# A change to a kernel

A Trainium2 kernel in raw Bass. Each change is traced through the code before it is run; then its result is given, and at the end why.

## The inputs

From the reference program:

~~~python
D_MODEL = 1024
BATCH = 1
SEQ = 512
DEPTH = 1
CHUNK = 64
D_MIX = D_MODEL
SSD_HEADS = 8
SSD_HEAD_DIM = 64
SSD_INNER = SSD_HEADS * SSD_HEAD_DIM
SSD_GROUPS = 2
SSD_STATE = 128
CONV_WIDTH = 4
SSD_CONV_DIM = SSD_INNER + 2 * SSD_GROUPS * SSD_STATE
ATT_HEADS = 8
ATT_HEAD_DIM = 64
ATT_INNER = ATT_HEADS * ATT_HEAD_DIM
Q_BLOCK = 128
N_EXPERT_GROUPS = 4
EXPERTS_PER_GROUP = 4
N_EXPERTS = N_EXPERT_GROUPS * EXPERTS_PER_GROUP
TOP_K = 2
D_FF_EXPERT = 512
DEEPNORM_ALPHA = (2.0 * DEPTH) ** 0.25
DEEPNORM_BETA = (8.0 * DEPTH) ** -0.25
LN_EPS = 1e-5
RMS_EPS = 1e-5
IN_SIZES = (SSD_INNER, SSD_CONV_DIM, SSD_HEADS, ATT_INNER, ATT_INNER, ATT_INNER, ATT_HEADS)
D_IN_PROJ = SSD_INNER + SSD_CONV_DIM + SSD_HEADS + 3 * ATT_INNER + ATT_HEADS
DEPTH_2 = 2
N_MIXERS = 2
N_ATTN_LAYERS = (DEPTH_2 + 1) // 2
N_RWKV_LAYERS = DEPTH_2 // 2
DA_HEADS = 8
DA_HEAD_DIM = D_MODEL // (2 * DA_HEADS)
DA_QBLOCK = 128
RW_HEAD = 64
RW_HEADS = D_MODEL // RW_HEAD
RW_GN_EPS = 64e-5
def setup_inputs(seed=0):
    out = dict(first_inputs(seed))
    for name, value in second_inputs(seed + 1).items():
        if name != "x":
            out[name + "_2"] = value
    return out
def setup_inputs(seed=0):
    import zlib
    import numpy as np
    out = dict(_drawn_inputs(seed))
    spreads = {}
    factors = {'conv_b': 3.993,
     'router_group_b': 5.462,
     'router_expert_b': 5.397,
     'attn_subln_g_2': 6.278,
     'rw_w1_2': 8.0,
     'rw_w2_2': 8.0,
     'rw_a0_2': 5.613,
     'rw_k_k_2': 8.0,
     'rw_k_a_2': 8.0,
     'rw_lnx_g_2': 22.646,
     'rw_lnx_b_2': 23.475,
     'moe_rg_b_2': 6.131,
     'moe_re_b_2': 6.286}
    for name, (base, spread) in spreads.items():
        noise = np.random.default_rng([zlib.crc32(name.encode()), seed]).standard_normal(out[name].shape)
        drawn = base * np.exp(spread * noise) if base else spread * noise
        out[name] = __import__('jax').numpy.asarray(drawn.astype(out[name].dtype))
    for name, factor in factors.items():
        out[name] = (out[name] * factor).astype(out[name].dtype)
    return out
~~~

## The kernel

This version passes the check below. Parts that the changes do not touch are left out, as marked.

~~~python
from contextlib import ExitStack
import numpy as np
import concourse.bass as bass
from concourse import mybir
F32 = mybir.dt.float32
I32 = mybir.dt.int32
U32 = mybir.dt.uint32
ALU = mybir.AluOpType
ACT = mybir.ActivationFunctionType
AX = mybir.AxisListType.X
P = 128
T = 512
D = 1024
NT = T // P
NK = D // P
CH = 512
SLOTS = 6
# ... lines 18 to 24 left out
HEADS = 8
HD = 64
# ... lines 27 to 33 left out
SCALE = HD ** -0.5
# ... lines 35 to 39 left out
DECAY_LORA, AAA_LORA, GATE_LORA = 64, 64, 160
# ... lines 41 to 43 left out
        self.sem = sem
        self.total = 0
    def take(self, n):
        base = self.total
        self.total += n
        return base
class Chain:
    def __init__(self, eng, steps):
        self.eng, self.steps = eng, steps
# ... lines 53 to 56 left out
def build(nc, a, out, stop=None):
    ctx = ExitStack()
    with ctx:
# ... lines 60 to 65 left out
        xt_mem = sb("xt_mem", NK * T)
        xT = xt_mem[:, :].rearrange("p (k t) -> p k t", k=NK)
        arena = sb("arena", 16448)
        rows = sb("rows", 2 * D)
        cst = sb("cst", 8 * P + BLK + 64)
        small = sb("small", 760)
        ps = ctx.enter_context(nc.psum_tensor("ps", [P, 8, 512], F32))
# ... lines 73 to 75 left out
        ident, mask_qk, mask_sq, before, ones, low_ts, low_st, upto_st = (const(n) for n in range(8))
# ... lines 77 to 80 left out
        eps_gn = cols[:, 2:3]
        def view(mem, at, *shape):
            n = int(np.prod(shape))
            v = mem[:, at:at + n]
            if len(shape) == 2:
                return v.rearrange("p (a b) -> p a b", a=shape[0])
            if len(shape) == 3:
                return v.rearrange("p (a b c) -> p a b c", a=shape[0], b=shape[1])
            return v
        def slot(n):
            return ring[:, n * NK * CH:(n + 1) * NK * CH]
        arrived = [signal(f"chunk_arrived{n}") for n in range(SLOTS)]
        arrived_x = [signal(f"third_expert_{kind}_arrived") for kind in ("first_half", "second_half", "down")]
        loaded = signal("params_loaded")
        x_loaded = signal("x_loaded")
        router_in = signal("router_loaded")
        mixer_params = signal("mixer_params_loaded")
        zeroed = signal("xybuf_zeroed")
        consts = signal("consts_ready")
        mm = signal("matmuls_done")
        tr = signal("transposes_done")
        ev = signal("act_evacuated")
        padded = signal("queries_padded")
# ... lines 104 to 115 left out
        act_a = signal("act_a_done")
        act_b = signal("act_b_done")
        dve_a = signal("dve_a_done")
        dve_b = signal("dve_b_done")
        dve_c = signal("dve_c_done")
        w_in = a["w_in"][0]
        stream = []
        mixer_at, moe_at = [], []
# ... lines 124 to 138 left out
        def stream_mixer(sp, first, last):
            for n in range(first, last):
                if n - SLOTS in used:
                    sp.wait_ge(*used[n - SLOTS])
                if stream[n] is not None:
                    load_chunk(sp, n)
                else:
                    l = max(i for i in range(3) if moe_at[i] <= n)
                    load_expert_chunk(sp, l, (n - moe_at[l]) // 3, (n - moe_at[l]) % 3, n)
# ... lines 148 to 151 left out
                def _(pe):
                    for k in range(NK):
                        for j in range(NT):
                            ins = pe.transpose(ps[:, k, j * P:(j + 1) * P], src(j, k), ident)
                        ins.then_inc(tr.sem, 1)
                @block.scalar
                def _(act):
                    for k in range(0, NK, 2):
                        act.wait_ge(tr.sem, t0 + k + 1)
                        act.activation(dst[:, k, :], ps[:, k, :], ACT.Copy)
                @block.vector
                def _(dve):
                    for k in range(1, NK, 2):
                        dve.wait_ge(tr.sem, t0 + k + 1)
                        dve.tensor_copy(dst[:, k, :], ps[:, k, :])
# ... lines 167 to 187 left out
            dve.wait_ge(rows_in[j].sem, n0["rows"][j] + 32)
# ... lines 189 to 239 left out
            def load(dst, src):
                pool.dma_start(dst, src).then_inc(router_in.sem, 16)
# ... lines 242 to 264 left out
                def _(sp):
                    sp.dma_start(x_tok, a["x"][0].rearrange("(j p) d -> p j d", p=P)).then_inc(x_loaded.sem, 16)
                    stream_mixer(sp, 0, 1)
                    sp.wait_ge(x_loaded.sem, l0 + 16)
                @block.scalar
                def _(act):
                    def load(dst, src):
                        act.dma_start(dst, src).then_inc(mixer_params.sem, 16)
# ... lines 273 to 335 left out
                def _(sp):
                    sp.wait_ge(mixer_params.sem, params)
                    stream_mixer(sp, first + 1, first + 12)
                @block.gpsimd
                def _(pool):
                    link = Chain(pool, pool_chain)
                    link(pool.memset(xbc[:, :, 0:CONV_W - 1], 0.0))
                    pool.wait_ge(mixer_params.sem, params)
                    pool.tensor_tensor(bgate, bgate, sign, ALU.mult).then_inc(consts.sem, 1)
# ... lines 345 to 437 left out
                def _(pool):
                    with nc.allow_non_contiguous_dma("one value per partition"):
                        pool.dma_start(coef[0:HEADS, :], a["a_log"][0].unsqueeze(1)).then_inc(loaded.sem, 16)
                    pool.memset(gates[64:P, :], 0.0)
                    pool.dma_start(dskip, a["d_skip"][0].partition_broadcast(P)).then_inc(loaded.sem, 16)
                    pool.wait_ge(loaded.sem, l0 + 32)
                @block.scalar
                def _(act):
                    link = Chain(act, act_chain)
                    act.wait_ge(loaded.sem, l0 + 32)
                    act.activation(coef[0:HEADS, :], coef[0:HEADS, :], ACT.Exp).then_inc(act_a.sem, 1)
                    link(act.activation(tmp, gate_u, ACT.Abs))
                    link(act.activation(tmp, tmp, ACT.Exp, scale=-1.0))
                    act.activation(tmp, tmp, ACT.Ln, bias=one_col[0:64, :]).then_inc(act_a.sem, 1)
                    for j in range(NT):
                        act.wait_ge(tr.sem, t0 + j + 1)
                        act.activation(xs_tok[:, j, :], ps[:, j, :], ACT.Copy).then_inc(act_a.sem, 1)
# ... lines 455 to 508 left out
                def _(pool):
                    pool.dma_start(gnorm, a["ssd_norm_g"][0].partition_broadcast(P)).then_inc(loaded.sem, 16)
# ... lines 511 to 589 left out
        def attention_stage(n_comp, q, k, v, dv_head, put, lam=None, forget=False, heads_out=None):
# ... lines 591 to 593 left out
            DEEP = 8
# ... lines 595 to 624 left out
            with nc.Block() as block:
# ... lines 626 to 629 left out
                    def _(pool):
                        link = Chain(pool, pool_chain)
                        link(pool.memset(queries[0][HD:P, :], 0.0))
                        for h in range(HEADS):
                            if h >= 2:
                                pool.wait_ge(pe_a.sem, m0 + NT * (h - 1))
                            if h == 1:
                                link(pool.memset(queries[1][0:HD, :], 0.0))
                            at = slice(h % 2 * HD, (h % 2 + 1) * HD)
                            pool.tensor_copy(queries[h % 2][at, :], q(h, 0)).then_inc(padded.sem, 1)
                            pool.wait_ge(padded.sem, p0 + h + 1)
                            if h == 1:
                                pool.memset(zeros, 0.0).then_inc(consts.sem, 1)
                    @block.sync
                    def _(sp):
                        sp.wait_ge(consts.sem, z0 + 1)
                        sp.dma_start(xybuf.rearrange("(r p) d -> p r d", p=P),
                                     zeros.unsqueeze(1).to_broadcast([P, xybuf.shape[0] // P, D])).then_inc(zeroed.sem, 16)
                        sp.wait_ge(zeroed.sem, zeroed.take(16) + 16)
                if normed:
                    @block.gpsimd
                    def _(pool):
                        for h in range(HEADS):
                            pool.wait_ge(ev.sem, u0 + NT * (h + 1))
                            if h >= 2:
                                pool.wait_ge(dve_c.sem, d0 + h - 1)
                            oh = o2[:, :, h * P:(h + 1) * P]
                            pool.tensor_tensor(squares[h % 2].rearrange("p (j d) -> p j d", j=NT), oh, oh, ALU.mult).then_inc(padded.sem, 1)
# ... lines 658 to 724 left out
                def _(act):
# ... lines 726 to 742 left out
                    for s in range(STEPS):
                        if s < jobs:
                            for c in range(n_comp):
# ... lines 746 to 748 left out
                                act.activation(prob[s % 2][c][:, 0:width(s)], score(s, c), ACT.Exp,
                                               bias=st[:, s % DEEP, 2 + c:3 + c], scale=SCALE,
# ... lines 751 to 754 left out
                        if 0 <= n < jobs:
# ... lines 756 to 759 left out
                            act.activation(turned[n % 2][:, 0:width(n)], ps[:, 4 + at % 2, 0:width(n)], ACT.Copy,
                                           scale=-1.0 if n_comp == 2 else 1.0).then_inc(act_b.sem, 1)
# ... lines 762 to 769 left out
                def _(dve):
# ... lines 771 to 797 left out
                    def scale_head(h):
                        for b, (start, end) in enumerate(batches):
                            if h == start:
                                of = cols[:, 16 + NT * start:16 + NT * end]
# ... lines 802 to 823 left out
        def project_and_experts(l, alpha, mT, g_src, b_src, g_src_2, b_src_2, last=False):
# ... lines 825 to 829 left out
            def take(*shape, dt=F32):
                v = view(arena, at[0], *shape)
                at[0] += int(np.prod(shape))
                return v.bitcast(dt) if dt != F32 else v
# ... lines 834 to 881 left out
            m0, l0, n0 = mm.take(2 * NT), loaded.take(64), {"stat": stat.take(NT), "sq": sq.take(NT)}
# ... lines 883 to 886 left out
            with nc.Block() as block:
                @block.sync
                def _(sp):
# ... lines 890 to 894 left out
                    def load(e, q, kind):
                        if q == 2:
                            sp.dma_start(third_at[kind], expert_src(l, e, kind)).then_inc(arrived_x[kind].sem, 16)
                        else:
                            load_expert_chunk(sp, l, e, kind, c0 + 3 * q + kind)
# ... lines 900 to 931 left out
                def _(pe):
                    NR_, wr, brow = router_at(l)
                    def turn(j, c):
                        pe.wait_ge(*at_step("rows_added", 2 * j + c + 1))
                        for k in range(4):
                            to = (4 * c + k) * P
# ... lines 938 to 1025 left out
                def _(act):
                    for j in range(NT):
# ... lines 1028 to 1034 left out
                        act.activation(x_tok[:, j, :], x_tok[:, j, :], ACT.Identity, bias=mean_var[:, j, 1:2],
                                       scale=mean_var[:, j, 3:4]).then_inc(steps["normed"].sem, 1)
# ... lines 1037 to 1212 left out
        def last_norm_stage(alpha, w1, w2, slots_i):
            y1, y2 = view(arena, NK * T, NT, D), view(arena, 2 * NK * T, NT, D)
            n0, l0, d0, o0 = tail_bases(), loaded.total, dve_b.take(NT), stored.take(16 * NT)
            with nc.Block() as block:
                @block.sync
                def _(sp):
                    for j in range(NT):
                        sp.wait_ge(dve_b.sem, d0 + j + 1)
                        sp.dma_start(out[0, j * P:(j + 1) * P, :], x_tok[:, j, :]).then_inc(stored.sem, 16)
                    sp.wait_ge(stored.sem, o0 + 16 * NT)
                @block.gpsimd
                def _(pool):
                    gather_rows(pool, y1, y2, slots_i)
                @block.scalar
                def _(act):
                    alpha_rows(act, alpha)
                    for j in range(NT):
                        norm_rows(act, j, n0)
                @block.vector
                def _(dve):
                    link = Chain(dve, dve_chain)
                    def finish(j):
                        dve.wait_ge(ln_done.sem, n0["normed"] + j + 1)
                        gain_rows(dve, link, j).then_inc(dve_b.sem, 1)
                    dve.wait_ge(loaded.sem, l0)
                    for j in range(NT):
                        update_rows(dve, link, j, n0, y1, y2, w1, w2)
                        if j > 0:
                            finish(j - 1)
                    finish(NT - 1)
# ... lines 1243 to 1249 left out
        def norm_qkv_stage(alpha, w1, w2, slots_i):
            first, y1, y2 = after_experts(1)
            jobs = [(c, j) for j in range(NT) for c in range(2)] + [(c, j) for c in range(2, 6) for j in range(4)]
            n0, l0, lam0, d0 = tail_bases(), loaded.total, loaded.take(32), dve_b.take(1)
            m0, e0 = mm.take(24), ev.take(24)
# ... lines 1255 to 1258 left out
            x0, a0 = dve_a.take(1), act_a.take(1)
            with nc.Block() as block:
                @block.sync
                def _(sp):
                    sp.wait_ge(rows_in[0].sem, n0["rows"][0] + 32)
                    load_chunk(sp, first + 3)
                    sp.wait_ge(stat.sem, n0["stat"] + NT)
                    for n in range(first + 4, first + SLOTS):
                        load_chunk(sp, n)
                    stream_mixer(sp, first + SLOTS, first + 12)
                @block.gpsimd
                def _(pool):
                    gather_rows(pool, y1, y2, slots_i)
                    pool.wait_ge(dve_b.sem, d0 + 1)
                    pool.dma_start(lam_rows, a["attn_lambda_2"][0].partition_broadcast(P)).then_inc(loaded.sem, 16)
                    with nc.allow_non_contiguous_dma("one value per partition"):
                        pool.dma_start(subln, a["attn_subln_g_2"][0].unsqueeze(1)).then_inc(loaded.sem, 16)
# ... lines 1276 to 1296 left out
                def _(act):
                    alpha_rows(act, alpha)
                    act.wait_ge(loaded.sem, l0)
                    for j in range(NT):
                        norm_rows(act, j, n0)
                        take_rows(act, j, n0)
                    for n, (c, j) in enumerate(jobs):
                        act.wait_ge(mm.sem, m0 + n + 1)
                        dst = v2[:, j, c * CH:(c + 1) * CH] if c < 2 else (q2, k2)[(c - 2) // 2][:, 4 * (c % 2) + j, :]
                        act.activation(dst, ps[:, n % 8, :], ACT.Copy).then_inc(ev.sem, 1)
                    act.wait_ge(dve_a.sem, x0 + 1)
                    act.activation(sums_of, sums_of, ACT.Exp).then_inc(act_a.sem, 1)
# ... lines 1309 to 1325 left out
        rT = view(arena, 0, NK, T)
        k3 = view(arena, NK * T, NK, T)
        v3 = view(arena, 2 * NK * T, NT, D)
        w2a2 = rows[:, 0:D]
        h_wa = rows[:, D:D + T]
        h_g = rows[:, D + T:D + 2 * T]
        h_g2 = small[0:GATE_LORA - P, 40:40 + T]
# ... lines 1333 to 1336 left out
        def norm_rkv_stage(alpha, w1, w2, slots_i):
# ... lines 1338 to 1342 left out
            lora = slot((first + 3) % SLOTS)
# ... lines 1344 to 1350 left out
            t0, n0, l0, d0 = tr.take(1), tail_bases(), loaded.total, dve_b.take(1)
            m0, e0, p0 = mm.take(28), ev.take(28), mixer_params.take(16 * 11)
            x0, c0 = dve_a.take(NT + 5), consts.take(3)
            for c in range(6):
                used[first + c] = (mm.sem, m0 + (7, 8, 16, 20, 24, 28)[c])
            with nc.Block() as block:
                @block.sync
                def _(sp):
                    def load(dst, src):
                        sp.dma_start(dst, src).then_inc(mixer_params.sem, 16)
# ... lines 1361 to 1380 left out
                def _(pool):
                    link = Chain(pool, pool_chain)
                    pool.memset(param_rows, 0.0).then_inc(consts.sem, 1)
                    gather_rows(pool, y1, y2, slots_i)
                    link(pool.memset(same_head, 0.0))
                    pool.memset(same_head[0:HD, 0:HD], 1.0)
                    pool.memset(same_head[HD:P, HD:P], 1.0).then_inc(consts.sem, 1)
                @block.vector
                def _(dve):
# ... lines 1390 to 1396 left out
                    def mix_tile(j):
                        of = slice(j * P, (j + 1) * P)
# ... lines 1399 to 1422 left out
                def _(pe):
# ... lines 1424 to 1426 left out
                    for n, job in enumerate(jobs):
# ... lines 1428 to 1454 left out
                        ins.then_inc(mm.sem, 1)
                        if n < NT - 1:
                            if n == NT - 2:
                                pe.wait_ge(consts.sem, c0 + 3)
                            turn_rows(pe, n + 1, n0)
                @block.scalar
                def _(act):
                    alpha_rows(act, alpha)
                    act.wait_ge(tr.sem, t0 + 1)
                    act.activation(mu, ps[:, 7, 0:6 * NK].rearrange("p (n k) -> p n k", n=6), ACT.Copy)
                    act.activation(par, ps[:, 7, 6 * NK:(6 + N_PAR) * NK].rearrange("p (n k) -> p n k", n=N_PAR), ACT.Copy)\
                       .then_inc(consts.sem, 1)
                    act.wait_ge(loaded.sem, l0)
                    for j in range(NT):
                        norm_rows(act, j, n0)
                        take_rows(act, j, n0)
                    for n, job in enumerate(jobs):
                        act.wait_ge(mm.sem, m0 + n + 1)
                        bank = ps[:, n % 8, :]
                        if len(job) < 3:
                            dst, src, f = {"w": (h_wa[0:64, :], bank[0:64, :], ACT.Tanh), "a": (h_wa[64:128, :], bank[64:128, :], ACT.Copy),
                                           "g": (h_g, bank, ACT.Sigmoid), "g2": (h_g2, bank[0:GATE_LORA - P, :], ACT.Sigmoid)}[job]
                            act.wait_ge(dve_b.sem, d0 + 1)
                        else:
                            name, c, j = job
# ... lines 1480 to 1485 stand in the diff
            logd, lr, cum, before_d, inv, decay, kk, norm = (view(mem[0], n * T, T) for n in range(8))
            H = RC
            UNITS = 8
            XX = view(mem[1], 0, UNITS, 2 * H)
# ... lines 1490 to 1497 left out
            keep, rkr, RQ = (view(arena, spare + n * T, T) for n in range(3))
            RH = view(arena, spare + 3 * T, UNITS, P)
# ... lines 1500 to 1503 left out
            B_tok, K_tok, V = (view(xt_mem, n * T, NT, P) for n in (4, 5, 6))
            keys = view(xt_mem, 7 * T, T)
# ... lines 1506 to 1513 left out
            PAIRS = ((0, 7), (4, 3), (2, 2), (6, 1))
            READY = (3, 4)
            ROUNDS = RB.bit_length() - 2
# ... lines 1517 to 1523 stand in the diff
            p_s, d_s = signal("wkv_state_product").sem, signal("wkv_state").sem
            chain_v = signal("wkv_dve_chain").sem
            PREPARE_LINKS, TURN_LINKS = 8, 9
            STEPS = NC_R - 2
            class LoopChain:
                def __init__(self, eng, sem, base, turn, n):
                    self.eng, self.sem, self.base, self.turn, self.n, self.at = eng, sem, base, turn, n, 0
                def __call__(self, ins):
                    self.at += 1
                    ins.then_inc(self.sem, 1)
                    self.eng.wait_ge(self.sem, self.turn * self.n + self.base + self.at)
            def rows_of(e):
                return slice(e * HD, (e + 1) * HD)
            def tile_of(mem3, n):
                return mem3[:, bass.ds(n, 1), :].rearrange("p o t -> p (o t)")
            def state(c):
                return NN[:, 0, :] if c == 1 else S[:, c, :]
# ... lines 1541 to 1547 stand in the diff
                        pool.tensor_copy(lora2, w2a2[:, bass.ds(n * P, P)]).then_inc(E["lora2"], 1)
                    def take_v(n):
                        pool.tensor_copy(V, v3[:, :, bass.ds(n * P, P)]).then_inc(E["val"], 1)
                    def start_inverses(n):
                        for g, (u, _) in enumerate(PAIRS):
                            xt = XX[:, u:u + 2, H:2 * H]
# ... lines 1554 to 1559 stand in the diff
                            take_lora2(i + 1)
# ... lines 1561 to 1566 stand in the diff
                            start_inverses(i + 1)
                    link = Chain(pool, pool_chain)
                    link(pool.memset(keep, 1.0))
# ... lines 1570 to 1574 left out
                    for e in range(2):
                        link(pool.memset(low_st_d[e * H:e * H + RB, RB:H], 0.0))
                        link(pool.tensor_copy(eye[rows_of(e), :], ident[rows_of(e), rows_of(e)]))
                    pool.tensor_copy(cols[:, 32:33], one_col).then_inc(consts.sem, 1)
# ... lines 1579 to 1583 left out
                def _(pe):
                    def lora(n):
# ... lines 1586 to 1589 left out
                        ins.then_inc(E["lora"], 1)
# ... lines 1591 to 1597 left out
                    def wide(n):
# ... lines 1599 to 1621 left out
                    def products(jj):
                        for j in (2 * jj, 2 * jj + 1):
                            for n, src in enumerate((B_T, K_T)):
                                for h in range(2):
                                    for e in range(2):
                                        at, to = slice(h * H, (h + 1) * H), (2 * (j % 2) + n) * P
# ... lines 1628 to 1653 left out
                    def turn(i, more):
# ... lines 1655 to 1749 left out
                        ins.then_inc(E["yy"], 1)
# ... lines 1751 to 1760 left out
                def _(act):
                    def sigmoids(n):
                        act.wait_ge(E["lora"], n + 1)
                        act.wait_ge(E["par"], n + 1)
                        act.activation(logd, ps[:, 4, :], ACT.Sigmoid, bias=pcol[:, W0:W0 + 1])
                        act.activation(lr, ps[:, 5, :], ACT.Sigmoid, bias=pcol[:, A0:A0 + 1]).then_inc(E["sig"], 1)
                    def roots(n):
                        act.wait_ge(E["sums"], n + 1)
                        act.activation(heads, ps[:, 4, 0:2 * NT], ACT.Sqrt).then_inc(E["roots"], 1)
                    def exponentials(n):
                        act.wait_ge(E["shift"], n + 1)
# ... lines 1772 to 1777 stand in the diff
                            if r == 0:
                                act.wait_ge(d_akm, i * 4 + READY[half])
                            src, dst = ps[:, half, :].rearrange("p (u c) -> p u c", u=4), XX[:, 4 * half:4 * half + 4, :]
                            if r == ROUNDS - 1:
                                src, dst = src[:, :, 0:H], dst[:, :, 0:H]
                            act.activation(dst, src, ACT.Copy).then_inc(a_sq, 1)
                    def turn(i, more):
                        take_squares(i, 0)
                        if more:
                            sigmoids(i + 1)
                        act.wait_ge(E["turned"], 3 * i + 1)
                        act.activation(RH.rearrange("p (e j) c -> p j e c", e=2)[:, :, :, 0:HD],
                                       ps[:, 6, :].rearrange("p (j e c) -> p j e c", j=NT, e=2), ACT.Copy).then_inc(E["tok"], 1)
# ... lines 1791 to 1798 stand in the diff
                           .then_inc(E["tok"], 1)
                        take_squares(i, 2)
                        act.wait_ge(E["akv"], i + 1)
                        act.activation(RH[:, :, HD:P], ps[:, 7, :].rearrange("p (u c) -> p u c", u=UNITS), ACT.Copy)\
                           .then_inc(E["rh"], 1)
                        take_squares(i, 3)
                        if more:
                            exponentials(i + 1)
                        for n, (bank, dst) in enumerate(((2, QC), (0, Z))):
                            act.wait_ge(E["solves"], 6 * i + 2 * n + 1)
                            act.activation(dst[:, 0:4, :], ps[:, bank, :].rearrange("p (u c) -> p u c", u=4), ACT.Copy)\
                               .then_inc(E["act_half"], 1)
# ... lines 1811 to 1815 left out
                def _(dve):
                    c0 = consts.total + 1
                    def squares(n, link):
# ... lines 1819 to 1851 left out
                    def take_low(n):
                        dve.wait_ge(E["low"], n + 1)
                        dve.tensor_tensor(XX[:, :, 0:H].rearrange("p (e j) c -> p e j c", e=2),
                                          ps[:, 0:2, 0:2 * P].rearrange("p e (j c) -> p e j c", j=NT),
                                          low_ts_d.unsqueeze(1).unsqueeze(1).to_broadcast([P, 2, NT, H]), ALU.mult).then_inc(E["lowm"], 1)
                    def take_products(n, g):
                        u, bank = PAIRS[g]
                        dve.wait_ge(p_akm, n * 4 + g + 1)
                        dve.tensor_tensor(XX[:, u:u + 2, H:2 * H], ps[:, bank, :].rearrange("p (u c) -> p u c", u=2)[:, :, 0:H],
                                          low_st_d.unsqueeze(1).to_broadcast([P, 2, H]), ALU.mult)
                        dve.tensor_tensor(AKM[:, u:u + 2, :, :].rearrange("p u n c -> p (u n c)").rearrange("p (n c) -> p n c", c=P),
                                          ps[:, bank, :].rearrange("p (n c) -> p n c", c=P),
                                          masks.unsqueeze(1).to_broadcast([P, 4, P]), ALU.mult).then_inc(d_low, 1)
                    def add_products(i, r):
                        for half in range(2):
                            t = TT[:, 4 * half:4 * half + 4, :]
# ... lines 1868 to 1882 stand in the diff
                            keys_2(i + 1, link)
                        add_products(i, 2)
                        if more:
                            unit_kk(i + 1, link)
                        add_products(i, 3)
                        for n, (bank, dst) in enumerate(((3, QC), (1, Z))):
                            dve.wait_ge(E["solves"], 6 * i + 2 * n + 2)
                            dve.tensor_copy(dst[:, 4:8, :], ps[:, bank, :].rearrange("p (u c) -> p u c", u=4)).then_inc(E["dve_half"], 1)
                            if more and n == 0:
                                dve.wait_ge(E["tok"], 3 * i + 3)
                                dve.wait_ge(E["rq"], i + 1)
                                operands_1(i + 1, link)
                            if more and n == 1:
                                operands_2(i + 1, link)
                        for half in range(2):
                            dve.wait_ge(E["solves"], 6 * i + 5 + half)
                            dve.wait_ge(E[("act_half", "dve_half")[half]], 2 * i + 1)
                            qc = QC[:, 4 * half:4 * half + 4, :]
                            dve.tensor_tensor(qc, qc, ps[:, 2 + half, :].rearrange("p (u c) -> p u c", u=4), ALU.add)\
                               .then_inc(E["q2c"], 1)
# ... lines 1903 to 1905 left out
                        dve.wait_ge(E["mn"], 2 * i + 1)
# ... lines 1907 to 1913 left out
                        for c in range(2, NC_R):
# ... lines 1915 to 1919 left out
                            if c == 2:
# ... lines 1921 to 1923 left out
                                dve.tensor_tensor(rq, rq, ps[:, 2:4, 0:2 * P].rearrange("p h (j t) -> p h j t", j=NT), ALU.add)\
                                   .then_inc(E["r2c"], 1)
# ... lines 1926 to 1929 left out
                        dve.wait_ge(E["yy"], i + 1)
                        dve.tensor_copy(tile_of(rT, i).rearrange("p (j e v) -> p e j v", j=NT, e=2),
                                        ps[:, 4:6, 0:2 * P].rearrange("p e (j v) -> p e j v", j=NT)).then_inc(E["yc"], 1)
# ... lines 1933 to 1935 left out
                    dve.memset(spot, 0.0).then_inc(E["yc"], 1)
                    dve.wait_ge(consts.sem, c0)
                    link = LoopChain(dve, chain_v, 0, 0, 0)
                    squares(0, link)
# ... lines 1940 to 1947 left out
                    assert link.at == PREPARE_LINKS, link.at
                    take_low(0)
                    for g in range(4):
# ... lines 1951 to 2032 stand in the diff
                @block.sync
                def _(sp):
                    sp.dma_start(out[0].rearrange("(j p) d -> p j d", p=P), x_tok).then_inc(stored.sem, 16)
                    sp.wait_ge(stored.sem, o0 + 16)
        def program():
# ... lines 2038 to 2044 left out
            mT = view(arena, 0, NK, T)
            transpose_stage(lambda j, k: (merged_s if k < 4 else merged_a)[:, j, (k % 4) * P:(k % 4 + 1) * P], mT)
            routed = project_and_experts(0, ALPHA_1, mT, a["ln1_g"][0], a["ln1_b"][0], a["ln2_g"][0], a["ln2_b"][0])
# ... lines 2048 to 2050 left out
            attention_stage(2, lambda h, c: q2[HD * c:HD * (c + 1), h, :], lambda h, c: k2[HD * c:HD * (c + 1), h, :],
                            v2, 2 * HD, lambda h, j: o2[:, j, h * P:(h + 1) * P], lam=lam, heads_out=mT)
            routed = project_and_experts(1, ALPHA_2, mT, a["ln1_g_2"][0], a["ln1_b_2"][0], a["ln2_g_2"][0], a["ln2_b_2"][0])
            norm_rkv_stage(ALPHA_2, *routed)
# ... lines 2055 to 2064 stand in the diff
        if stop:
            store_stage()
_INS = ["x", "w_in", "b_in", "conv_w", "conv_b", "a_log", "d_skip", "ssd_norm_g", "ln1_g", "ln1_b",
# ... lines 2068 to 2070 left out
        "rw_a2_2", "rw_g1_2", "rw_g2_2", "rw_k_k_2", "rw_k_a_2", "rw_r_k_2", "rw_lnx_g_2", "rw_lnx_b_2",
        "rw_v0_2", "rw_v1_2", "rw_v2_2",
        "moe_rg_w_2", "moe_rg_b_2", "moe_re_w_2", "moe_re_b_2"]
_OUT_SHAPE = (1, T, D)
# ... lines 2075 to 2084 left out
    E = gate.shape[0]
# ... lines 2086 to 2110 left out
~~~

## The check

Each version is built for the chip and then run in the instruction-level simulator with its race detector on. The run must end, and the outputs must be finite and agree with the reference within bounds. A version can fail by a data race, a semaphore race, a deadlock, NaN or inf, wrong values, a read of memory that it has not written, or a refusal by the build. The simulator fills memory that was never written with NaN and refuses most reads of bytes that still belong to an earlier tile.

## Change 1, to the kernel above

~~~diff
--- before.py
+++ after.py
@@ -1480,6 +1480,29 @@
                             src, f = bank, ACT.Copy
                             dst = v3[:, j, c * CH:(c + 1) * CH] if name == "v" else (rT if name == "r" else k3)[:, 4 * c + j, :]
                         act.activation(dst, src, f).then_inc(ev.sem, 1)
+        wkv_mem = [slot((mixer_at[2] + 2 + n) % SLOTS) for n in range(4)]
+        ln_g, ln_b = (view(wkv_mem[3], 2048 + n * D, D) for n in range(2))
+        y_squares, y_added, y_added_2 = (view(wkv_mem[1], at, T) for at in (1024, 1536, 2560))
+        g2a, g2b = view(arena, 3 * NK * T + 5 * T + P, D), w2a2
+        y_sums, y_vars = small[:, 720:728], [small[:, 728 + 8 * b:736 + 8 * b] for b in range(2)]
+        G2_LOADS = 4
+        def of_groups(v):
+            return v.unsqueeze(2).to_broadcast([P, 2 * NT, HD])
+        def y_groups(n):
+            return rT[:, n, :].rearrange("p (g v) -> p g v", v=HD)
+        def by_tiles(n):
+            return rT[:, n, :].rearrange("p (j v) -> p j v", j=NT)
+        def of_tiles(row, n):
+            return row[:, n * P:(n + 1) * P].unsqueeze(1).to_broadcast([P, NT, P])
+        def values_added(eng, link, n, to):
+            to4 = to.rearrange("p (j v) -> p j v", j=NT)
+            link(eng.tensor_tensor(to.rearrange("p (j e v) -> p j e v", j=NT, e=2),
+                                   v3[:, :, n * P:(n + 1) * P].rearrange("p j (e v) -> p j e v", e=2),
+                                   k3[:, n, 0:2 * NT].rearrange("p (j e) -> p j e", j=NT).unsqueeze(3).to_broadcast([P, NT, 2, HD]), ALU.mult))
+            return eng.tensor_tensor(to4, to4, of_tiles(ln_b, n), ALU.add)
+        def scaled_rows(eng, link, n, rstd):
+            link(eng.tensor_tensor(y_groups(n), y_groups(n), of_groups(rstd), ALU.mult))
+            link(eng.tensor_tensor(by_tiles(n), by_tiles(n), of_tiles(ln_g, n), ALU.mult))
         def wkv_stage():
             first = mixer_at[2]
             mem = [slot((first + 2 + n) % SLOTS) for n in range(4)]
@@ -1517,7 +1540,8 @@
             assert RC == 2 * RB
             names = ("lora2", "lora", "par", "sig", "sq", "shift", "sums", "roots", "exp", "inverse", "wide", "ops",
                      "turned", "tok", "val", "low", "lowm", "akv", "rh", "rq",
-                     "solves", "act_half", "dve_half", "q2c", "r2", "r2c", "y0", "mn", "mnc", "yy", "yc")
+                     "solves", "act_half", "dve_half", "q2c", "r2", "r2c", "y0", "mn", "mnc", "yy", "yc",
+                     "y_summed", "y_mean", "y_centred", "y_squared", "y_var", "y_dev", "y_rstd")
             E = {n: signal(f"wkv_{n}").sem for n in names}
             p_akm, d_low, d_akm, p_sq, a_sq, p_tt, d_tt = (signal(f"wkv_{n}").sem for n in (
                 "products", "low_masked", "masked", "squared", "squares_taken", "t_products", "t_added"))
@@ -1541,7 +1565,20 @@
             def turns(eng, turn):
                 for i in range(NK):
                     turn(i, i + 1 < NK)
+            g0 = mixer_params.take(16 * G2_LOADS)
             with nc.Block() as block:
+                @block.sync
+                def _(sp):
+                    def load(dst, src):
+                        sp.dma_start(dst, src).then_inc(mixer_params.sem, 16)
+                    load(ln_g, a["rw_lnx_g_2"][0].partition_broadcast(P))
+                    load(ln_b, a["rw_lnx_b_2"][0].partition_broadcast(P))
+                    load(g2a, a["rw_g2_2"][0][0:P])
+                    sp.wait_ge(E["lora"], NK)
+                    load(g2b[0:GATE_LORA - P, :], a["rw_g2_2"][0][P:GATE_LORA])
+                    sp.wait_ge(E["mnc"], NK)
+                    stream_mixer(sp, mixer_at[2] + 8, mixer_at[2] + 9)
+                    sp.wait_ge(mixer_params.sem, g0 + 16 * G2_LOADS)
                 @block.gpsimd
                 def _(pool):
                     def take_lora2(n):
@@ -1554,6 +1591,17 @@
                             pool.wait_ge(d_low, n * 4 + g + 1)
                             pool.tensor_tensor(TT[:, u:u + 2, :], xt, eye.unsqueeze(1).to_broadcast([P, 2, H]), ALU.add)
                             pool.tensor_tensor(AKM[:, u:u + 2, 0, :], AKM[:, u:u + 2, 0, :], xt, ALU.subtract).then_inc(d_akm, 1)
+                    def centre_rows(n):
+                        pool.wait_ge(E["y_mean"], n + 1)
+                        pool.tensor_tensor(y_groups(n), y_groups(n), of_groups(y_sums), ALU.add).then_inc(E["y_centred"], 1)
+                    def finish_rows(n):
+                        if n == 0:
+                            pool.wait_ge(mixer_params.sem, g0 + 16 * (G2_LOADS - 1))
+                        pool.wait_ge(E["tok"], 3 * n + 3)
+                        link(values_added(pool, link, n, y_added))
+                        pool.wait_ge(E["y_rstd"], n + 1)
+                        scaled_rows(pool, link, n, y_vars[n % 2])
+                        link(pool.tensor_tensor(rT[:, n, :], rT[:, n, :], y_added, ALU.add))
                     def turn(i, more):
                         if more:
                             pool.wait_ge(E["lora"], i + 1)
@@ -1561,6 +1609,10 @@
                         pool.wait_ge(E["ops"], i + 1)
                         pool.wait_ge(E["yc"], i + 1)
                         pool.tensor_copy(RQ.rearrange(tile4, j=NT), R_T).then_inc(E["rq"], 1)
+                        if i >= 1:
+                            centre_rows(i - 1)
+                        if i >= 2:
+                            finish_rows(i - 2)
                         if more:
                             pool.wait_ge(E["y0"], i + 1)
                             take_v(i + 1)
@@ -1772,6 +1824,11 @@
                         act.activation(decay, cum, ACT.Exp)
                         act.activation(inv, cum, ACT.Exp, scale=-1.0)
                         act.activation(before_d, before_d, ACT.Exp).then_inc(E["exp"], 1)
+                    def square_rows(n):
+                        act.wait_ge(E["y_centred"], n + 1)
+                        if n >= 1:
+                            act.wait_ge(E["y_var"], n)
+                        act.activation(y_squares, rT[:, n, :], ACT.Square).then_inc(E["y_squared"], 1)
                     def take_squares(i, r):
                         for half in range(2):
                             act.wait_ge(p_sq, i * 2 * ROUNDS + 2 * r + half + 1)
@@ -1791,8 +1848,13 @@
                         act.wait_ge(E["turned"], 3 * i + 2)
                         act.activation(B_tok, ps[:, 7, :].rearrange(tile4, j=NT), ACT.Copy).then_inc(E["tok"], 1)
                         take_squares(i, 1)
+                        if i >= 1:
+                            square_rows(i - 1)
                         if more:
                             roots(i + 1)
+                        if i >= 2:
+                            act.wait_ge(E["y_var"], i - 1)
+                            act.activation(y_vars[i % 2], y_vars[i % 2], ACT.Sqrt, bias=eps_gn, scale=1.0 / HD).then_inc(E["y_dev"], 1)
                         act.wait_ge(E["turned"], 3 * i + 3)
                         act.activation(K_tok, ps[:, 6, :].rearrange(tile4, j=NT), ACT.Copy)
                         act.activation(k3[:, bass.ds(i, 1), 0:2 * NT], ps[:, 5, 0:2 * NT].unsqueeze(1), ACT.Copy)\
@@ -1868,15 +1930,32 @@
                             dve.wait_ge(p_tt, i * 2 * ROUNDS + 2 * r + half + 1)
                             dve.tensor_tensor(t, t, ps[:, 2 + half, 0:2 * P].rearrange("p (u c) -> p u c", u=4), ALU.add)\
                                .then_inc(d_tt, 1)
+                    def row_means(n):
+                        dve.wait_ge(E["yc"], n + 2)
+                        if n >= 1:
+                            dve.wait_ge(E["y_centred"], n)
+                        dve.tensor_reduce(y_sums, y_groups(n), AX, ALU.add).then_inc(E["y_summed"], 1)
+                        dve.wait_ge(E["y_summed"], n + 1)
+                        dve.tensor_scalar(y_sums, y_sums, -1.0 / HD, None, ALU.mult).then_inc(E["y_mean"], 1)
+                    def row_variances(n):
+                        dve.wait_ge(E["y_squared"], n + 1)
+                        dve.tensor_reduce(y_vars[n % 2], y_squares.rearrange("p (g v) -> p g v", v=HD), AX, ALU.add).then_inc(E["y_var"], 1)
                     def turn(i, more):
                         link = LoopChain(dve, chain_v, PREPARE_LINKS, i, TURN_LINKS)
                         link(dve.tensor_copy(p_end, decay[:, RC - 1::RC]))
                         if more:
                             squares(i + 1, link)
+                        if i >= 1:
+                            row_means(i - 1)
                         add_products(i, 0)
                         if more:
                             log_decays(i + 1, link)
+                        if i >= 1:
+                            row_variances(i - 1)
                         add_products(i, 1)
+                        if i >= 2:
+                            dve.wait_ge(E["y_dev"], i - 1)
+                            dve.reciprocal(y_vars[i % 2], y_vars[i % 2]).then_inc(E["y_rstd"], 1)
                         if more:
                             inverse_norms(i + 1, link)
                             keys_1(i + 1, link)
@@ -1951,82 +2030,71 @@
                         take_products(0, g)
                     turns(dve, turn)
             consts.take(1)
-        def wkv_out_stage():
-            y = arena[:, 0:NK * T].rearrange("p (n v) -> p n v", v=HD)
-            by_tile = "p (c j v) -> p c j v"
-            yc = arena[:, 0:NK * T].rearrange(by_tile, c=NK, j=NT)
-            squares = arena[:, NK * T:2 * NK * T].rearrange("p (n v) -> p n v", v=HD)
-            added = xt_mem[:, :].rearrange("p (n v) -> p n v", v=HD)
-            added_c = xt_mem[:, :].rearrange(by_tile, c=NK, j=NT)
-            halves = [slice(32 * n, 32 * (n + 1)) for n in range(2)]
-            g2a, g2b, ln_g, ln_b = (view(arena, 3 * NK * T + n * D, D) for n in range(4))
-            bonus_all = view(rows, 128, NK, NT, 2)
-            mean, var = view(rows, 0, 64), view(rows, 64, 64)
-            l0, x0, a0, m0, b0 = loaded.take(64), dve_a.take(4), act_a.take(3), mm.take(2 * NT), consts.take(1)
-            def by_channel(row):
-                return row.rearrange("p (c v) -> p c v", c=NK).unsqueeze(2).to_broadcast([P, NK, NT, P])
+        def wkv_out_stage(mT):
+            LAST = NK - 1
+            x0, v0, n0 = dve_a.take(3), act_a.take(2), padded.take(2)
+            m0, t0, e0, d0 = mm.take(NK), tr.take(NK), ev.take(NK), dve_b.take(NK)
+            f0, params = dve_c.take(1), mixer_params.total
             with nc.Block() as block:
                 @block.sync
                 def _(sp):
-                    sp.wait_ge(loaded.sem, l0 + 64)
-                    stream_mixer(sp, mixer_at[2] + 8, mixer_at[2] + 12)
+                    c = mixer_at[2] + 8
+                    stream_mixer(sp, c + 2, c + 3)
+                    sp.wait_ge(padded.sem, n0 + 2)
+                    sp.wait_ge(dve_c.sem, f0 + 1)
+                    stream_mixer(sp, c + 1, c + 2)
+                    stream_mixer(sp, c + 3, c + 4)
                 @block.gpsimd
                 def _(pool):
-                    for dst, src in ((g2a, a["rw_g2_2"][0][0:P]), (g2b[0:GATE_LORA - P, :], a["rw_g2_2"][0][P:GATE_LORA]),
-                                     (ln_g, a["rw_lnx_g_2"][0].partition_broadcast(P)),
-                                     (ln_b, a["rw_lnx_b_2"][0].partition_broadcast(P))):
-                        pool.dma_start(dst, src).then_inc(loaded.sem, 16)
                     link = Chain(pool, pool_chain)
-                    pool.wait_ge(dve_a.sem, x0 + 1)
-                    for c in range(NK):
-                        ins = pool.tensor_tensor(added_c[:, c, :, :].rearrange("p j (e v) -> p j e v", e=2),
-                                                 v3[:, :, c * P:(c + 1) * P].rearrange("p j (e v) -> p j e v", e=2),
-                                                 bonus_all[:, c, :, :].unsqueeze(3).to_broadcast([P, NT, 2, HD]), ALU.mult)
-                    link(ins)
-                    pool.wait_ge(loaded.sem, l0 + 64)
-                    pool.tensor_tensor(added_c, added_c, by_channel(ln_b), ALU.add).then_inc(consts.sem, 1)
+                    values_added(pool, link, LAST, y_added_2).then_inc(padded.sem, 1)
+                    link(values_added(pool, link, LAST - 1, y_added))
+                    pool.wait_ge(dve_a.sem, x0 + 3)
+                    scaled_rows(pool, link, LAST - 1, y_vars[(LAST - 1) % 2])
+                    pool.tensor_tensor(rT[:, LAST - 1, :], rT[:, LAST - 1, :], y_added, ALU.add).then_inc(padded.sem, 1)
                 @block.tensor
                 def _(pe):
-                    pe.wait_ge(loaded.sem, l0 + 64)
-                    for n in range(2 * NT):
-                        j, c = n // 2, n % 2
-                        pe.matmul(ps[:, n, :], h_g[:, j * P:(j + 1) * P], g2a[:, c * CH:(c + 1) * CH], start=True, stop=False)
-                        pe.matmul(ps[:, n, :], h_g2[:, j * P:(j + 1) * P], g2b[0:GATE_LORA - P, c * CH:(c + 1) * CH],
-                                  start=False, stop=True).then_inc(mm.sem, 1)
+                    pe.wait_ge(mixer_params.sem, params)
+                    for c in range(NK):
+                        if c >= 4:
+                            pe.wait_ge(dve_b.sem, d0 + c - 3)
+                        of = slice(c * P, (c + 1) * P)
+                        pe.matmul(ps[:, c % 4, :], g2a[:, of], h_g, start=True, stop=False)
+                        pe.matmul(ps[:, c % 4, :], g2b[0:GATE_LORA - P, of], h_g2, start=False, stop=True).then_inc(mm.sem, 1)
+                        if c == LAST - 1:
+                            pe.wait_ge(padded.sem, n0 + 2)
+                        if c == LAST:
+                            pe.wait_ge(dve_c.sem, f0 + 1)
+                        for j in range(NT):
+                            ins = pe.transpose(ps[:, 4 + c % 4, j * P:(j + 1) * P], rT[:, c, j * P:(j + 1) * P], ident)
+                        ins.then_inc(tr.sem, 1)
                 @block.scalar
                 def _(act):
-                    for n, half in enumerate(halves):
-                        act.wait_ge(dve_a.sem, x0 + 2 + n)
-                        act.activation(squares[:, half, :], y[:, half, :], ACT.Square).then_inc(act_a.sem, 1)
-                    act.wait_ge(dve_a.sem, x0 + 4)
-                    act.activation(var, var, ACT.Sqrt, bias=eps_gn).then_inc(act_a.sem, 1)
+                    act.wait_ge(dve_a.sem, x0 + 1)
+                    act.activation(y_squares, rT[:, LAST, :], ACT.Square).then_inc(act_a.sem, 1)
+                    act.wait_ge(dve_a.sem, x0 + 2)
+                    act.activation(small[:, 728:744], small[:, 728:744], ACT.Sqrt, bias=eps_gn, scale=1.0 / HD).then_inc(act_a.sem, 1)
+                    for c in range(NK):
+                        act.wait_ge(tr.sem, t0 + c + 1)
+                        act.activation(mT[:, c, :], ps[:, 4 + c % 4, :], ACT.Copy).then_inc(ev.sem, 1)
                 @block.vector
                 def _(dve):
                     link = Chain(dve, dve_chain)
-                    wide = [P, 32, HD]
-                    dve.tensor_copy(bonus_all.rearrange("p c j e -> p c (j e)"), k3[:, :, 0:2 * NT]).then_inc(dve_a.sem, 1)
-                    link(dve.tensor_reduce(mean, y, AX, ALU.add))
-                    link(dve.tensor_scalar(mean, mean, 1.0 / HD, None, ALU.mult))
-                    for half in halves:
-                        dve.tensor_tensor(y[:, half, :], y[:, half, :], mean[:, half].unsqueeze(2).to_broadcast(wide), ALU.subtract)\
-                           .then_inc(dve_a.sem, 1)
-                    for n, half in enumerate(halves):
-                        dve.wait_ge(act_a.sem, a0 + n + 1)
-                        ins = dve.tensor_reduce(var[:, half], squares[:, half, :], AX, ALU.add)
-                    link(ins)
-                    dve.tensor_scalar(var, var, 1.0 / HD, None, ALU.mult).then_inc(dve_a.sem, 1)
-                    dve.wait_ge(loaded.sem, l0 + 64)
-                    link(dve.tensor_tensor(yc, yc, by_channel(ln_g), ALU.mult))
-                    dve.wait_ge(act_a.sem, a0 + 3)
-                    link(dve.reciprocal(var, var))
-                    link(dve.tensor_tensor(y, y, var.unsqueeze(2).to_broadcast([P, 64, HD]), ALU.mult))
-                    dve.wait_ge(consts.sem, b0 + 1)
-                    link(dve.tensor_tensor(y, y, added, ALU.add))
-                    for n in range(2 * NT):
-                        j, c = n // 2, n % 2
-                        dve.wait_ge(mm.sem, m0 + n + 1)
-                        dve.tensor_tensor(yc[:, 4 * c:4 * c + 4, j, :], yc[:, 4 * c:4 * c + 4, j, :],
-                                          ps[:, n, :].rearrange("p (c v) -> p c v", c=4), ALU.mult)
+                    link(dve.tensor_reduce(y_sums, y_groups(LAST), AX, ALU.add))
+                    link(dve.tensor_scalar(y_sums, y_sums, -1.0 / HD, None, ALU.mult))
+                    dve.tensor_tensor(y_groups(LAST), y_groups(LAST), of_groups(y_sums), ALU.add).then_inc(dve_a.sem, 1)
+                    dve.wait_ge(act_a.sem, v0 + 1)
+                    dve.tensor_reduce(y_vars[LAST % 2], y_squares.rearrange("p (g v) -> p g v", v=HD), AX, ALU.add).then_inc(dve_a.sem, 1)
+                    dve.wait_ge(act_a.sem, v0 + 2)
+                    dve.reciprocal(small[:, 728:744], small[:, 728:744]).then_inc(dve_a.sem, 1)
+                    dve.wait_ge(dve_a.sem, x0 + 3)
+                    scaled_rows(dve, link, LAST, y_vars[LAST % 2])
+                    dve.wait_ge(padded.sem, n0 + 1)
+                    dve.tensor_tensor(rT[:, LAST, :], rT[:, LAST, :], y_added_2, ALU.add).then_inc(dve_c.sem, 1)
+                    for c in range(NK):
+                        dve.wait_ge(ev.sem, e0 + c + 1)
+                        dve.wait_ge(mm.sem, m0 + c + 1)
+                        dve.tensor_tensor(mT[:, c, :], mT[:, c, :], ps[:, c % 4, :], ALU.mult).then_inc(dve_b.sem, 1)
         def store_stage():
             o0 = stored.take(16)
             with nc.Block() as block:
@@ -2055,10 +2123,8 @@
             if stop == "x2":
                 return
             wkv_stage()
-            wkv_out_stage()
             mT3 = view(arena, NK * T, NK, T)
-            y3 = rT.rearrange("p c (j v) -> p c j v", j=NT)
-            transpose_stage(lambda j, k: y3[:, k, j, :], mT3)
+            wkv_out_stage(mT3)
             routed = project_and_experts(2, ALPHA_2, mT3, a["ln1_g_2"][1], a["ln1_b_2"][1], a["ln2_g_2"][1], a["ln2_b_2"][1], last=True)
             last_norm_stage(ALPHA_2, *routed)
         program()
~~~

### Trace

1. Hunks in order.
- Helpers: `wkv_mem`, `ln_g`/`ln_b` (slot of `mixer_at[2]+5`, columns 2048 to 4095), `y_squares`, `y_added`, `y_added_2` (slot of `mixer_at[2]+3`, at 1024, 1536, 2560), `g2a` (arena 14976 to 15999), `g2b = w2a2`, `y_sums`/`y_vars` (`small` 720 to 743).
- Seven new semaphores `y_summed` to `y_rstd`.
- A sync program in the wkv block: four loads on `mixer_params`, one streamed chunk.
- Pool: `centre_rows(i-1)` and `finish_rows(i-2)`.
- Scalar: `square_rows(i-1)` and a Sqrt. Vector: means, variances, reciprocal.
- `wkv_out_stage(mT)` rewritten: tiles 6 and 7, gate matmuls in banks 0-3, transposes in banks 4-7.
- `program()`: the separate transpose stage is dropped.

2. Loads. `g0` reserves 64 counts. Pool waits for `g0 + 48` in turn 2. Could the fourth load fill that count? It is issued after `sp.wait_ge(E["lora"], NK)`. The eighth lora product needs the eighth `lora2`, which pool copies in turn 6, after its wait in turn 2. So only three loads can have contributed, and 48 is their full sum. The Trainium skill's DMA page says only the full count of 16 per transfer shows landed data; 48 from three transfers meets that.

3. `g2b` overwrites `w2a2`. Its reader is `pool.tensor_copy(lora2, w2a2[...])`, and the last copy feeds the last lora product, so `E["lora"] >= 8` closes this. `h_g` occupies `rows[:, D+T:]` and is untouched; `h_g2` occupies `small` 40 to 551, clear of 720 to 743.

4. Vector turn i, `row_means(i-1)`. It waits `yc >= i+1`. The memset of `spot` gives 1 and tile 0 gives 2, so tile i-1 gives i+1. Turn 1 needs 2, turn 4 needs 5, turn 7 needs 8: all reached at the end of the turn before. `y_sums` is rewritten only after `y_centred >= n`, so pool has read it. The scaling waits `y_summed`, and pool adds after `y_mean`. This chain is closed.

5. Squares. Scalar waits `y_centred >= n+1`, and `y_var >= n` before overwriting `y_squares`. Vector reduces after `y_squared >= n+1` into `y_vars[n % 2]`. Has pool finished with that buffer from tile n-2? Pool runs `finish_rows(n-2)` in turn n with every step linked, then `centre_rows(n)` in turn n+1, which `square_rows(n)` and then the reduction need. The order holds.

6. Root and reciprocal, turn i. Scalar waits `y_var >= i-1`, meaning tile i-2, and uses `y_vars[i % 2]`, the same parity. Vector waits `y_dev >= i-1`; pool waits `y_rstd >= i-1`. Tile counts: turn 2 handles tile 0, turn 7 handles tile 5. `scaled_rows` writes the tile only after the square of it was consumed, through this same chain.

7. Can the new waits form a cycle? In turn i, vector sits in `row_variances(i-1)` before `add_products(i, 1)`. It needs scalar past `take_squares(i, 1)`. That needs the round-1 squares, which the round-1 T products follow. Pool's centring needs `row_means`, already issued, and `ops`, `yc` from turn i-1. Pool's `rq` comes before centring. Scalar's root sits behind `roots(i+1)`, whose sums need `squares(i+1)`, issued earlier in the turn; vector already waited for the roots in `inverse_norms`. Pool then waits for `y_rstd` before `take_v(i+1)` and `start_inverses(i+1)`, both for the next turn. The tensor engine's exact order is left out; nothing printed closes a loop.

8. The streamed chunk. Chunk `mixer_at[2]+8` goes to the slot of `+2`, which holds `logd` to `norm`, after `E["mnc"] >= NK`. How many `mnc` increments a turn makes is left out, as are possible later aliases there. `mn` is waited for at `2 * i + 1`, so a count of two per turn is conceivable for `mnc`, and then the load would be early. The printed lines do not show it.

9. Hidden overlap. `XX` takes 0 to 1023 of its slot, given H = 64, and the scratch begins at 1024, skipping 2048 to 2559 and using 2560 only in the later stage. `RH` ends at spare + 5T, and `g2a` leaves a further P columns. These gaps fit an existing layout, but lines 1490 to 1497, 1500 to 1503 and 1506 to 1513 are not shown.

10. Arithmetic. `(j e v)` gives group j*2+e, matching `k3[:, n, 0:2*NT]`. The mean is added negated, the Sqrt has scale 1/64 and `eps_gn`, then gain, then v times bonus plus `ln_b`. This equals the removed computation. Pool operands are all in SBUF. Pool's first operation has three free dims, as the removed one had.

11. Output stage, start. Tile 6 is centred and its squared sum is in `y_vars[0]`; tile 7 goes to `y_vars[1]`, and one Sqrt and one reciprocal cover 728 to 743. `dve_a` receives 3, `act_a` 2, `padded` 2, `dve_c` 1, equal to the takes. Scalar's square waits x0+1, the reduction v0+1, Sqrt x0+2, reciprocal v0+2, pool and vector x0+3. Vector adds `y_added_2` after `padded` n0+1.

12. Is `mT` safe? It is `view(arena, NK * T, ...)`, the bytes of `k3`. Pool still reads the bonus in `k3[:, 6]` and `k3[:, 7]`. Scalar writes `mT[:, 6]` after transpose 6, and that follows `pe.wait_ge(padded.sem, n0 + 2)`, when both pool reads are over. Tile 7 comes later still. Tiles 0 to 5 have no reader left. The collision is avoided.

13. PSUM. At c = 4 the tensor engine waits `dve_b` d0+1: gate bank 0 was read by vector, and vector had waited `ev` e0+1, so bank 4 was copied. At c = 7 it waits d0+4, covering banks 3 and 7. Gate shape: `g2a[:, of]` transposed by `h_g` gives channels by tokens, the layout of the transpose. No two engines share a bank without waits between them.

14. Remaining chunks. `c+2` goes to the slot of `+4`, not used here. `c+1` and `c+3` overwrite scratch and `ln_g`/`ln_b`, after `padded` n0+2 and `dve_c` f0+1, when pool and vector are done. The removed `loaded.take(64)` goes together with its loads and waits.

15. Weighing. No fault is found in the printed lines. The riskiest visible access is the write of `mT` over the bonus columns of `k3`, closed by the `padded` wait at `c == LAST - 1`. The residual risk lies in the unseen layout and in `mnc`. The forecast is a pass.

Verdict before the run: it passes the check (chance of passing: 77 in 100).

### Result

The version passed the check. It also gave the right result on a Trainium2 chip.

## Why change 1 passed

A near version deadlocked:

~~~text
DeadlockException: Deadlock detected!
simulate(): machine quiescent with 8 timeline(s) still parked — deadlock:
  The program has branches, so an instruction said to be still to come may never run.
  Core 0: PL is stuck at I-8180 (TensorTensor, kernel.py:1504): wkv_y_rstd (Sem221) is 5 and must be >= 6. Everything found on this core that adds to it has run; DVE I-13121 (Reciprocal, kernel.py:1958) is the last in program order.
[cut]
~~~

From that version to this one:

~~~diff
--- before.py
+++ after.py
@@ -1853,5 +1853,5 @@
                         if more:
                             roots(i + 1)
-                        if more and i >= 2:
+                        if i >= 2:
                             act.wait_ge(E["y_var"], i - 1)
                             act.activation(y_vars[i % 2], y_vars[i % 2], ACT.Sqrt, bias=eps_gn, scale=1.0 / HD).then_inc(E["y_dev"], 1)
@@ -1954,5 +1954,5 @@
                             row_variances(i - 1)
                         add_products(i, 1)
-                        if more and i >= 2:
+                        if i >= 2:
                             dve.wait_ge(E["y_dev"], i - 1)
                             dve.reciprocal(y_vars[i % 2], y_vars[i % 2]).then_inc(E["y_rstd"], 1)
~~~

The near version breaks at the last turn of the wkv loop, where `more` is false. Pool runs `finish_rows(i - 2)` under `if i >= 2:`, so turns 2 to 7 finish tiles 0 to 5, and each waits `E["y_rstd"]` for `n + 1`: 1 up to 6. The code itself gives the rule: the producers must run on exactly those six turns.

In the passing version both do. Scalar's Sqrt raises `y_dev`, and vector's `reciprocal` raises `y_rstd`, each under `if i >= 2:`, six increments each. Tiles 6 and 7 have no such wait; they get their root and reciprocal in `wkv_out_stage`.

The near version wrote `if more and i >= 2:` in both places. Turn 7 then drops out, leaving turns 2 to 6, five increments. The message names the pair: pool's TensorTensor I-8180 waits with `wkv_y_rstd` at 5 and needs 6, everything found that adds to it has run, and DVE's Reciprocal I-13121 is the last. Tile 5 never receives its scale. The surrounding `if more:` lines prepare turn i+1 and rightly stop there; this work belongs to turn i-2 and may not.

The passing version also gave the right result on the chip. The near version on a chip: not run, but the missing increment lies in its program, so pool would likely wait there too.

The trace in hindsight. The forecast was right. Step 6 decided it: it matched `y_dev` and `y_rstd` to tile i-2 and ran the last trip, "turn 7 handles tile 5", the trip that the near version lost.

Step 7 is false in "vector already waited for the roots in `inverse_norms`": vector's `reciprocal` stands before `inverse_norms(i + 1, link)` in the turn, so that call comes later. The body of `inverse_norms` is also left out. The absence of a cycle there is settled by the run.

Steps 8 and 9 rested on left-out lines: the number of `mnc` increments, and the layout around `spare`. The pass shows no race from either in the simulated run. The other counts recompute.

To carry over. When work for tile i-2 is folded into a pipelined loop, count producer and consumer trips separately on the last turn, and check that no guard meant for preparing turn i+1 (`more`) covers the trailing work.
